# A change to a kernel

A Trainium2 kernel in raw Bass. Each change is traced through the code before it is run; then its result is given, and at the end why.

## The inputs

From the reference program:

~~~python
D_MODEL = 1024
BATCH = 1
SEQ = 512
DEPTH = 1
GRID_W = 64
CTX_LEN = 256
MIX_WIDTH = D_MODEL
POOL_WIDTH = MIX_WIDTH // 2
N_POOL_GROUPS = 4
POOL_GROUP_DIM = POOL_WIDTH // N_POOL_GROUPS
POOL_WINDOWS = (2, 4, 8, 16)
ATTN_WIDTH = MIX_WIDTH - POOL_WIDTH
N_HEADS = 8
HEAD_DIM = ATTN_WIDTH // N_HEADS
NA_KH = 8
NA_KW = 16
NA_QB = 16
NA_KB = 32
NA_NCB = GRID_W // NA_QB
D_FF = 4 * D_MODEL
N_MOD = 6
EPS = 1e-6
N_MEM = 256
MLA_HEADS = 4
QK_NOPE = 128
QK_ROPE = 64
QK_HEAD = QK_NOPE + QK_ROPE
V_HEAD = 128
Q_LORA = 384
KV_LORA = 256
ROPE_THETA = 10000.0
Q_BLOCK = 128
HG_HEADS = 4
HG_DK = 128
HG_DV = 128
HG_CHUNK = 64
MEM_HEADS = 4
MEM_HEAD_DIM = 128
MLA_WIDTH = MLA_HEADS * V_HEAD
HG_KWIDTH = HG_HEADS * HG_DK
HG_WIDTH = HG_HEADS * HG_DV
MEM_WIDTH = MEM_HEADS * MEM_HEAD_DIM
MIX_WIDTH_2 = MLA_WIDTH + HG_WIDTH + MEM_WIDTH
D_FF_2 = -(-8 * D_MODEL // (3 * 256)) * 256
IN_WIDTH = Q_LORA + KV_LORA + QK_ROPE + 2 * HG_KWIDTH + 2 * HG_WIDTH + MEM_WIDTH
def setup_inputs(seed=0):
    out = dict(first_inputs(seed))
    for name, value in second_inputs(seed + 1).items():
        if name != "x":
            out[name + "_2"] = value
    return out
def setup_inputs(seed=0):
    import zlib
    import numpy as np
    out = dict(_drawn_inputs(seed))
    spreads = {}
    factors = {'rpb': 8.0,
     'q_a_norm_2': 3.98,
     'mla_q_norm_2': 4.108,
     'mla_k_norm_2': 4.073,
     'hg_lb_logits_2': 8.0,
     'hg_out_norm_2': 4.307,
     'mem_q_norm_2': 3.57,
     'mla_out_norm_2': 3.622,
     'mem_out_norm_2': 3.83,
     'norm_ffn_2': 2.766}
    for name, (base, spread) in spreads.items():
        noise = np.random.default_rng([zlib.crc32(name.encode()), seed]).standard_normal(out[name].shape)
        drawn = base * np.exp(spread * noise) if base else spread * noise
        out[name] = __import__('jax').numpy.asarray(drawn.astype(out[name].dtype))
    for name, factor in factors.items():
        out[name] = (out[name] * factor).astype(out[name].dtype)
    return out
~~~

## The kernel

This version passes the check below. Parts that the changes do not touch are left out, as marked.

~~~python
from contextlib import ExitStack
import numpy as np
import concourse.bass as bass
from concourse import mybir
F32 = mybir.dt.float32
F32R = mybir.dt.float32r
U8 = mybir.dt.uint8
I32 = mybir.dt.int32
ALU = mybir.AluOpType
ACT = mybir.ActivationFunctionType
AX = mybir.AxisListType.X
EPS = 1e-6
NEG = -1e30
NRAW = 4
NHL = 3
AHEAD = 2
CB = 8
VEC = {}
def _vec_layout():
    at = 0
    for name, n in (("b_mod", 48), ("g_pre_mix", 8), ("g_post_mix", 8), ("g_pre_mlp", 8), ("g_post_mlp", 8),
                    ("pool_scale", 4), ("norm_mix_2", 8), ("norm_mem_2", 8), ("q_a_norm_2", 3),
                    ("kv_a_norm_2", 2), ("mla_q_n", 1), ("mla_q_r", 1), ("mla_k_n", 1), ("mla_k_r", 1),
                    ("lb0", 4), ("lb1", 4), ("hg_out_norm_2", 4), ("mem_q", 1), ("mem_k", 1),
                    ("mla_out_norm_2", 4), ("mem_out_norm_2", 4), ("norm_ffn_2", 8), ("cc", 16)):
        VEC[name] = (at, n)
        at += n
    return at
NVEC = _vec_layout()
O_ID, O_PERM, O_NA, O_CAUSAL, O_INVF, NCST = 0, 128, 256, 1024, 1152, 1153
def plan_weights():
    plan = []
    def tile(name, m, ks, raw=False):
        plan.extend((name, k, m, raw) for k in ks)
    def wide(name, m0, ks):
        plan.extend((name, k, m0 + j, False) for k in ks for j in range(4))
    for m in range(16):
        tile("w_mod", m, range(8), True)
    nxt = 16
    for m in range(12):
        tile("w_in", m, range(8))
        for _ in range(3 if m < 8 else 2):
            tile("w_mod", nxt, range(8), True)
            nxt += 1
    assert nxt == 48
    wide("w_in", 12, range(8))
    for m in range(8):
        tile("w_out", m, range(8))
    for half in range(2):
        for m in range(16):
            tile("w_mlp_in", 16 * half + m, range(8))
        for m in range(8):
            tile("w_mlp_out", m, range(16 * half, 16 * half + 16))
    for m in range(4):
        tile("w_mem_kv_2", m, range(8))
    wide("w_mem_kv_2", 4, range(8))
    for m in (22, 23, 24, 25):
        tile("w_in_2", m, range(8))
    for m in range(3):
        tile("w_in_2", m, range(8))
    for m in (4, 5, 0, 1, 2, 3):
        tile("w_uq_2", m, range(3))
    plan.extend([None] * 6)
    for m in range(3, 6):
        tile("w_in_2", m, range(8))
    for m in range(4):
        tile("w_ukv_2", m, range(2))
    wide("w_ukv_2", 4, range(2))
    for m in (6, 7, 8, 9, 10, 11, 12, 13, 18, 19, 20, 21):
        tile("w_in_2", m, range(8))
    wide("w_in_2", 14, range(8))
    for m in range(8):
        tile("w_out_2", m, range(12))
    for half in range(2):
        for m in range(11):
            tile("w_gate_2", 11 * half + m, range(8))
            tile("w_up_2", 11 * half + m, range(8))
        for m in range(8):
            tile("w_down_2", m, range(11 * half, 11 * half + 11))
    assert len(plan) % CB == 0
    for c in range(0, len(plan), CB):
        assert len({b[3] for b in plan[c:c + CB] if b}) == 1
    return plan
PLAN = plan_weights()
NCHUNK = len(PLAN) // CB
class Eng:
    def __init__(self, e, sem):
        self.e, self.sem, self.n, self.seen = e, sem, 0, {}
    def wait(self, *toks):
        for t in toks:
            if t is None:
                continue
            if isinstance(t, list):
                self.wait(*t)
                continue
            sem, val = t
            if self.seen.get(sem.name, 0) < val:
                self.e.wait_ge(sem, val)
                self.seen[sem.name] = val
    def sig(self, ins):
        self.n += 1
        ins.then_inc(self.sem, 1)
        return (self.sem, self.n)
class Slot:
    def __init__(self, ap):
        self.ap, self.free, self.held = ap, [], False
    def take(self):
        assert not self.held
        self.held = True
        return self.free
    def give(self, *toks):
        assert self.held
        self.held = False
        self.free = list(toks)
class Ring:
    def __init__(self, slots):
        self.slots, self.i = slots, 0
    def next(self):
        s = self.slots[self.i % len(self.slots)]
        self.i += 1
        return s
def build(nc, xt, xn, ctxt, memt, pos, wall, vec, cst, invc, hmask, rpbg, poolw, out, dbg=None):
    ctx = ExitStack()
    with ctx:
        uid = [0]
        def sb(stack, name, shape, dt=F32):
            uid[0] += 1
            return stack.enter_context(nc.sbuf_tensor(f"{name}_{uid[0]}", shape, dt))
        def sem(name):
            return ctx.enter_context(nc.semaphore(name))
        T = Eng(nc.tensor, sem("s_pe"))
        V = Eng(nc.vector, sem("s_dve"))
        A = Eng(nc.scalar, sem("s_act"))
        G = Eng(nc.gpsimd, sem("s_pool"))
        S = Eng(nc.sync, sem("s_sp"))
        def op(E, waits, ins):
            E.wait(*waits)
            return E.sig(ins(E.e))
        dsem = [0]
        def dma(E, waits, pairs):
            E.wait(*waits)
            dsem[0] += 1
            s = sem(f"s_dma{dsem[0]}")
            for dst, src in pairs:
                E.e.dma_start(dst, src).then_inc(s, 16)
            return (s, 16 * len(pairs))
        def view(ap, off, dims):
            return bass.AP(ap.tensor, ap.offset + off, [list(ap.ap[0])] + dims)
# ... lines 149 to 152 left out
        hH = sb(ctx, "hH", [128, 8, 512], F32R)
        hL = sb(ctx, "hL", [128, 8, 512], F32R)
        vecs = sb(ctx, "vecs", [128, NVEC])
        cs = sb(ctx, "cst", [128, NCST])
        ones = sb(ctx, "ones", [128, 128])
        eps = sb(ctx, "eps", [128, 1])
        mod = sb(ctx, "mod", [128, 48, 2])
        coef = sb(ctx, "coef", [128, 5, 8])
# ... lines 161 to 164 left out
        banks = [Slot(ctx.enter_context(nc.psum_tensor(f"bank{i}", [128, 512], F32))[:, :]) for i in range(8)]
        LIN = Ring(banks[0:4])
        SC = Ring(banks[4:7])
        PT = Ring(banks[2:4])
        OUTB = Ring(banks[0:2])
        STAT = banks[7]
        def vc(name, j=0):
            at = VEC[name][0] + j
            return vecs[:, at:at + 1]
        def vcs(name):
            at, n = VEC[name]
            return vecs[:, at:at + n]
        ident = cs[:, O_ID:O_ID + 128]
        perm = cs[:, O_PERM:O_PERM + 128]
        class Stream:
            def __init__(self):
                self.sems = [sem(f"s_raw{i}") for i in range(NRAW)]
                self.raw_free = [[] for _ in range(NRAW)]
                self.hl_free = [[] for _ in range(NHL)]
                self.loaded, self.ready, self.slot = {}, {}, {}
                self.issued = self.prepared = self.nsplit = self.at = 0
                self.last = [[] for _ in range(NCHUNK)]
            def is_raw(self, c):
                return PLAN[c * CB][3]
            def load(self, c):
                assert c == self.issued
                s = c % NRAW
                S.wait(*self.raw_free[s])
                nc.sync.dma_start(raw[s][:, :], wall[c]).then_inc(self.sems[s], 16)
                self.loaded[c] = (self.sems[s], 16 * (c // NRAW + 1))
                self.issued += 1
            def freed(self, c, toks):
                self.raw_free[c % NRAW] = toks
                self.freed_set.add(c)
                while self.issued < NCHUNK and (self.issued - NRAW) in self.freed_set:
                    self.load(self.issued)
            def begin(self):
                self.freed_set = set()
                for c in range(NRAW):
                    self.load(c)
            def prepare(self, c):
# ... lines 206 to 221 left out
                self.freed(c, [rounded, rest])
            def block(self, name, k, m, width=1):
                while PLAN[self.at] is None:
                    self.at += 1
                assert PLAN[self.at][:3] == (name, k, m), (PLAN[self.at], name, k, m)
                c, p = divmod(self.at, CB)
                self.at += width
                while self.prepared <= min(c + AHEAD, NCHUNK - 1) and self.can_prepare(c):
                    self.prepare(self.prepared)
                ends = self.at % CB == 0 or PLAN[self.at] is None
                lo, hi = p * 128, (p + width) * 128
                if self.is_raw(c):
                    return raw[c % NRAW][:, lo:hi], None, self.ready[c], c if ends else None
                h = self.slot[c]
                return wH[h][:, lo:hi], wL[h][:, lo:hi], self.ready[c], c if ends else None
            def can_prepare(self, c):
                p = self.prepared
                if p not in self.loaded:
                    assert p > c
                    return False
                if self.is_raw(p) or p == c:
                    return True
                return sum(not self.is_raw(x) for x in range(c, p + 1)) <= NHL
            def used(self, c, tok):
                if self.is_raw(c):
                    self.freed(c, [tok])
                else:
                    self.hl_free[self.slot[c]] = [tok]
        W = Stream()
        def products(o, w_h, w_l, x_h, x_l, first, last):
            nc.tensor.matmul(o, w_h, x_h, start=first, stop=False)
            nc.tensor.matmul(o, w_h, x_l, start=False, stop=False)
            return nc.tensor.matmul(o, w_l, x_h, start=False, stop=last)
        def linear(name, m, ks, xs, outs):
            tok = None
            for n, k in enumerate(ks):
                w_h, w_l, ready, ends = W.block(name, k, m)
                T.wait(ready)
                for x, o in zip(xs, outs):
                    x_h, x_l, xt_ = x(k)
                    T.wait(xt_)
                    mm = products(o, w_h, w_l, x_h, x_l, n == 0, n == len(ks) - 1)
                if ends is not None or n == len(ks) - 1:
                    tok = T.sig(mm)
                if ends is not None:
                    W.used(ends, tok)
            return tok
        def linear_rows(name, m0, ks, tiles, outs):
            for n, k in enumerate(ks):
                w_h, w_l, ready, ends = W.block(name, k, m0, 4)
                T.wait(ready)
                for x, o in zip(tiles, outs):
                    x_h, x_l, xt_ = x(k)
                    T.wait(xt_)
                    nc.tensor.matmul(o, x_h, w_h, start=n == 0, stop=False)
                    nc.tensor.matmul(o, x_h, w_l, start=False, stop=False)
                    mm = nc.tensor.matmul(o, x_l, w_h, start=False, stop=n == len(ks) - 1)
                if ends is not None or n == len(ks) - 1:
                    tok = T.sig(mm)
                if ends is not None:
                    W.used(ends, tok)
            return tok
        def rest_of(E, src, high, low, toks):
            return op(E, toks, lambda e: e.tensor_tensor(low, src, high.bitcast(F32), ALU.subtract))
        def split(src, high, low, toks, war=(), E1=None, E2=None):
            a = op(E1 or A, [*toks, *war],
                   lambda e: e.activation(high, src, ACT.Copy) if (E1 or A) is A else e.tensor_copy(high, src))
            b = rest_of(E2 or G, src, high, low, [*toks, a, *war])
            return [a, b]
        class Squares:
            def __init__(self, n, E=None):
                self.slot = acc.next()
                self.war = self.slot.take()
                self.n, self.tok, self.E = n, None, E or G
                self.ap = self.slot.ap[:, 0:n]
            def add(self, src, toks):
                if self.tok is None:
                    self.tok = op(A, [*toks, *self.war], lambda e: e.activation(self.ap, src, ACT.Square))
                    return self.tok
                t = tmp.next()
                war = t.take()
                q = t.ap[:, 0:self.n]
                a = op(A, [*toks, *war], lambda e: e.activation(q, src, ACT.Square))
                self.tok = op(self.E, [a, self.tok],
                              lambda e: e.tensor_tensor(self.ap, self.ap, q, ALU.add))
                t.give(self.tok)
                return a
        def inv_rms(parts, n, features):
            war = STAT.take()
            T.wait(*war)
            for i, (sq, rows, toks) in enumerate(parts):
                T.wait(*toks)
                mm = nc.tensor.matmul(STAT.ap[:, 0:n], ones[rows[0]:rows[1], :], sq,
                                      start=i == 0, stop=i == len(parts) - 1)
            summed = T.sig(mm)
            r = rsr.next()
            war = r.take()
            rs = r.ap[:, 0:n]
            ln = op(A, [summed, *war], lambda e: e.activation(rs, STAT.ap[:, 0:n], ACT.Ln,
                                                              bias=eps[:, 0:1], scale=1.0 / features))
            STAT.give(ln)
            ex = op(A, [ln], lambda e: e.activation(rs, rs, ACT.Exp, scale=-0.5))
            return r, rs, ex, summed
        def norm_tiles(srcs, rs, rs_tok, gain, dst, toks, war=(), shift=None):
            done = []
            for j, src in enumerate(srcs):
                t = tmp.next()
                tw = t.take()
                n = src.shape[-1]
                f = t.ap[:, 0:n]
                if shift is None:
                    a = op(V, [rs_tok, *toks[j], *tw], lambda e: e.scalar_tensor_tensor(
                        out=f, in0=src, scalar=gain(j), in1=rs, op0=ALU.mult, op1=ALU.mult))
                else:
                    a = op(V, [rs_tok, *toks[j], *tw], lambda e: e.tensor_tensor(f, src, rs, ALU.mult))
                    a = op(A, [a], lambda e: e.activation(f, f, ACT.Identity, bias=shift(j), scale=gain(j)))
                high, low = dst(j)
                if j % 2:
                    d = split(f, high, low, [a], war, V, G)
                else:
                    d = split(f, high, low, [a], war, A, V)
                t.give(*d)
                done.append(d)
            return done
        def attention(items, scale):
            P = Ring([Slot(sb(ast, "P", [128, 512])[:, :]) for _ in range(3)])
            PTs = Ring([Slot(sb(ast, "PTs", [128, 512])[:, :]) for _ in range(2)])
            st = [dict() for _ in items]
            def scores(i):
                it, b = items[i], SC.next()
                st[i]["bank"] = b
                T.wait(*b.take(), *it["toks"])
                for lhsT, rhs, c0, c1, first, last in it["s"]:
                    mm = nc.tensor.matmul(b.ap[:, c0:c1], lhsT, rhs, start=first, stop=last)
                st[i]["s"] = T.sig(mm)
            def softmax(i):
                it, b = items[i], st[i]["bank"]
                w = it["w"]
                ready = [st[i]["s"]]
                for c0, c1, term, tt in it["add"]:
                    o = b.ap[:, c0:c1]
                    if len(term.shape) == 3:
                        o = o.rearrange("p (a b) -> p a b", b=term.shape[-1])
                    ready = [op(V, [*ready, *tt], lambda e: e.tensor_tensor(o, o, term, ALU.add))]
                sm = small.next()
                war = sm.take()
                mx = op(V, [*ready, *war], lambda e: e.tensor_reduce(sm.ap[:, 0:1], b.ap[:, 0:w], AX, ALU.max,
                                                                     negate=True))
                if scale != 1.0:
                    mx = op(V, [mx], lambda e: e.tensor_scalar(sm.ap[:, 0:1], sm.ap[:, 0:1], scale, None,
                                                               ALU.mult))
                p = P.next()
                pw = p.take()
                ex = op(A, [mx, *pw], lambda e: e.activation(p.ap[:, 0:w], b.ap[:, 0:w], ACT.Exp,
                                                             bias=sm.ap[:, 0:1], scale=scale,
                                                             accum_out=sm.ap[:, 1:2]))
                b.give(ex, mx)
                rc = op(V, [ex], lambda e: e.reciprocal(sm.ap[:, 2:3], sm.ap[:, 1:2]))
                nm = op(G, [ex, rc], lambda e: e.tensor_scalar(p.ap[:, 0:w], p.ap[:, 0:w], sm.ap[:, 2:3],
                                                               None, ALU.mult))
                sm.give(nm, rc)
                st[i]["p"], st[i]["nm"] = p, nm
            def turn(i):
                it, p = items[i], st[i]["p"]
                w = it["w"]
                b = PT.next()
                T.wait(*b.take(), st[i]["nm"])
                for c in range(0, w, 128):
                    mm = nc.tensor.transpose(b.ap[:, c:c + 128], p.ap[:, c:c + 128], ident)
                tr = T.sig(mm)
                p.give(tr)
                q = PTs.next()
                qw = q.take()
                E = A if i % 2 else V
                cp = op(E, [tr, *qw], lambda e: e.activation(q.ap[:, 0:w], b.ap[:, 0:w], ACT.Copy)
                        if E is A else e.tensor_copy(q.ap[:, 0:w], b.ap[:, 0:w]))
                b.give(cp)
                st[i]["q"], st[i]["cp"] = q, cp
            def values(i):
                it, q = items[i], st[i]["q"]
                o, war = it["out"]()
                T.wait(st[i]["cp"], *war, *it["vtoks"])
                for n, v in enumerate(it["v"]):
                    mm = nc.tensor.matmul(o, v, q.ap[:, 128 * n:128 * n + 128], start=n == 0,
                                          stop=n == len(it["v"]) - 1)
                pv = T.sig(mm)
                q.give(pv)
                if it["after"]:
                    it["after"](pv)
            n = len(items)
            for i in range(n + 3):
                if i < n:
                    scores(i)
                    softmax(i)
                if 0 <= i - 2 < n:
                    turn(i - 2)
                if 0 <= i - 3 < n:
                    values(i - 3)
        t_vec = dma(S, [], [(vecs[:, :], vec)])
        st1 = ExitStack()
        hcH = sb(st1, "hcH", [128, 8, 256], F32R)
        hcL = sb(st1, "hcL", [128, 8, 256], F32R)
        xin = ExitStack()
        xq = sb(xin, "xq", [128, 8, 512])
        t_x = [dma(S, [], [(xq[:, 4 * i:4 * i + 4, :], xt[:, 4 * i:4 * i + 4, :])]) for i in range(2)]
        W.begin()
        t_cst = dma(A, [], [(cs[:, :], cst)])
        xc = sb(xin, "xc", [128, 8, 256])
        t_c = dma(A, [], [(xc[:, :, :], ctxt)])
        t_xn = dma(A, [], [(xT[:, :, :], xn)])
        t_one = op(V, [], lambda e: e.memset(ones[:, :], 1.0))
        t_eps = op(V, [], lambda e: e.memset(eps[:, :], EPS))
        T.wait(t_one)
        A.wait(t_eps)
        t_cc = op(A, [t_vec], lambda e: e.activation(vcs("cc"), vcs("cc"), ACT.Silu))
        nc.scalar.preload_act_table_set("natural_log_exp_and_others")
        V.wait(t_vec)
        G.wait(t_vec)
        cc = vcs("cc")
        def mod_tile(m, o):
            for k in range(8):
                w, _, ready, ends = W.block("w_mod", k, m)
                T.wait(ready, t_cc)
                mm = nc.tensor.matmul(o, w, cc[:, 2 * k:2 * k + 2], start=k == 0, stop=k == 7)
            tok = T.sig(mm)
            W.used(ends, tok)
            return tok
        def mod_out(m0, m1, b, tok):
            bm = vcs("b_mod")[:, m0:m1]
            return op(V, [tok], lambda e: e.tensor_tensor(
                mod[:, m0:m1, :], b.ap[:, 0:2 * (m1 - m0)].rearrange("p (m a) -> p m a", a=2),
                view(bm, 0, [[1, m1 - m0], [0, 2]]), ALU.add))
        sq = Squares(512, V)
        for j in range(8):
            sq.add(xq[:, j, :], [t_x[j // 4]])
        sqc = Squares(256, V)
        for j in range(8):
            sqc.add(xc[:, j, :], [t_c])
        r1, rs1, t_rs1, u1 = inv_rms([(sq.ap, (0, 128), [sq.tok])], 512, 1024)
        sq.slot.give(u1)
        r2, rs2, t_rs2, u2 = inv_rms([(sqc.ap, (0, 128), [sqc.tok])], 256, 1024)
        sqc.slot.give(u2)
        b = LIN.next()
        T.wait(*b.take())
        for m in range(16):
            tok = mod_tile(m, b.ap[:, 2 * m:2 * m + 2])
        t_mod = mod_out(0, 16, b, tok)
        b.give(t_mod)
        gp = vcs("g_pre_mix")
        t_co = op(V, [t_mod], lambda e: e.scalar_tensor_tensor(
            out=coef[:, 0, :], in0=mod[:, 8:16, 0], scalar=1.0, in1=gp, op0=ALU.add, op1=ALU.mult))
        t_co = op(V, [t_mod], lambda e: e.scalar_tensor_tensor(
            out=coef[:, 1, :], in0=mod[:, 8:16, 1], scalar=1.0, in1=gp, op0=ALU.add, op1=ALU.mult))
        A.wait(t_co)
        t_h = norm_tiles([xq[:, j, :] for j in range(8)], rs1, t_rs1, lambda j: coef[:, 0, j:j + 1],
                         lambda j: (hH[:, j, :], hL[:, j, :]), [[t_x[j // 4]] for j in range(8)],
                         shift=lambda j: mod[:, j, 0:1])
        r1.give(*t_h[-1], *t_h[-2])
        t_hc = norm_tiles([xc[:, j, :] for j in range(8)], rs2, t_rs2, lambda j: coef[:, 1, j:j + 1],
                          lambda j: (hcH[:, j, :], hcL[:, j, :]), [[t_c]] * 8,
                          shift=lambda j: mod[:, j, 1:2])
        r2.give(*t_hc[-1], *t_hc[-2])
        X = lambda k: (hH[:, k, :], hL[:, k, :], t_h[k])
        XC = lambda k: (hcH[:, k, :], hcL[:, k, :], t_hc[k])
        xin.close()
        stage = [(E.sem, E.n) for E in (V, A, G)]
        for E in (V, A, G):
# ... lines 489 to 494 left out
        vC = sb(st1, "vC", [128, 2, 512])
        pst = ExitStack()
        up = sb(pst, "up", [128, 4, 528])
        pa = Ring([Slot(sb(pst, "pa", [128, 528])[:, :]) for _ in range(2)])
        icn = sb(pst, "icn", [128, 4, 512])
        pw = sb(pst, "pw", [128, 4, 128])
        t_pw = dma(A, [], [(pw[:, :, :], poolw), (icn[:, :, :], invc.partition_broadcast(128))])
        t_pad = [op(G, [], lambda e: e.memset(up[:, :, 0:8], 0.0)),
                 op(G, [], lambda e: e.memset(up[:, :, 520:528], 0.0))]
        mb = banks[7]
        mb_m0 = 16
        nxt = 16
        t_mods = []
        T.wait(*mb.take())
        t_u, t_q, t_k = [], [], []
        for m in range(12):
            b = LIN.next()
            T.wait(*b.take())
            if m < 8:
                tok = linear("w_in", m, range(8), [X], [b.ap])
            else:
                b2 = LIN.next()
                T.wait(*b2.take())
                tok = linear("w_in", m, range(8), [X, XC], [b.ap, b2.ap[:, 0:256]])
# ... lines 519 to 523 left out
            elif m < 8:
                e_ = op(A, [tok], lambda e: e.activation(qT[:, m - 4, :], b.ap, ACT.Copy, scale=0.125))
                t_q.append(e_)
            else:
                e_ = op(A, [tok], lambda e: e.activation(kT[:, m - 8, :], b.ap, ACT.Copy))
                e2 = op(A, [tok], lambda e: e.activation(kcT[:, m - 8, :], b2.ap[:, 0:256], ACT.Copy))
                b2.give(e2)
                t_k.append([e_, e2])
            b.give(e_)
            for _ in range(3 if m < 8 else 2):
                tok = mod_tile(nxt, mb.ap[:, 2 * (nxt - mb_m0):2 * (nxt - mb_m0) + 2])
                nxt += 1
        t_mod2 = mod_out(16, 48, mb, tok)
        mb.give(t_mod2)
        vb = [banks[i] for i in (0, 1, 2, 3, 4, 5)]
        for b in vb:
            T.wait(*b.take())
        tl = [lambda k, i=i: (hH[:, k, 128 * i:128 * i + 128], hL[:, k, 128 * i:128 * i + 128], t_h[k])
              for i in range(4)]
        tl += [lambda k, i=i: (hcH[:, k, 128 * i:128 * i + 128], hcL[:, k, 128 * i:128 * i + 128], t_hc[k])
               for i in range(2)]
        t_proj = linear_rows("w_in", 12, range(8), tl, [b.ap for b in vb])
        t_v = []
        for i, b in enumerate(vb):
            dst = vE[:, i, :] if i < 4 else vC[:, i - 4, :]
            E = A if i % 2 else V
            e_ = op(E, [t_proj], lambda e: e.activation(dst, b.ap, ACT.Copy) if E is A
                    else e.tensor_copy(dst, b.ap))
            b.give(e_)
            t_v.append(e_)
        t_vo = dma(G, t_v[0:4], [(vO[64 * h:64 * h + 64, i, :], vE[64 - 64 * h:128 - 64 * h, i + h, :])
                                 for i in range(3) for h in range(2)])
        t_mix = [None] * 8
        for g, w in enumerate((2, 4, 8, 16)):
            cur, cw, L, step = up[:, g, :], [t_u[g], *t_pad], 528, 1
# ... lines 559 to 575 left out
            t2 = op(G, [t1], lambda e: e.tensor_tensor(t.ap, t.ap, up[:, g, 8:520], ALU.subtract))
            b = LIN.next()
            T.wait(*b.take(), t2, t_pw)
            tok = T.sig(nc.tensor.matmul(b.ap, pw[:, g, :], t.ap, start=True, stop=True))
            t.give(tok)
            t = tmp.next()
            e_ = op(A, [tok, *t.take()], lambda e: e.activation(t.ap, b.ap, ACT.Copy, scale=vc("pool_scale", g)))
            b.give(e_)
            d = split(t.ap, hH[:, g, :], hL[:, g, :], [e_], [t_proj])
            t.give(*d)
            t_mix[g] = d
        pst.close()
        stage = [(E.sem, E.n) for E in (T, V, A, G)]
        for E in (V, A, G):
            E.wait(*stage)
        ast = ExitStack()
        bra = Ring([Slot(sb(ast, "bra", [128, 720])) for _ in range(2)])
        bms = Ring([Slot(sb(ast, "bms", [128, 3, 256])) for _ in range(2)])
        bsem = sem("s_bias")
        bias_n = [0]
        BM = {}
        def bias(h):
            s = bra.next()
            G.wait(*s.take())
            for i in range(16):
                nc.gpsimd.dma_start(s.ap[8 * i:8 * i + 8, 0:713],
                                    bass.AP(rpbg.tensor, rpbg.offset + 945 * h + 15 * i, [[1, 8], [1, 713]])
                                    ).then_inc(bsem, 16)
            bias_n[0] += 256
            t_ld = (bsem, bias_n[0])
            m = bms.next()
            war = m.take()
            toks = []
            for n, j0 in enumerate((16, 8, 0)):
                src = s.ap[:, :].rearrange("p (j f) -> p j f", f=15)[:, 16 - j0:48 - j0, 0:8][:, ::-1, ::-1]
                toks.append(op(V, [t_ld, t_cst, *war], lambda e: e.tensor_tensor(
                    m.ap[:, n, :].rearrange("p (j f) -> p j f", f=8), src,
                    cs[:, O_NA + 256 * n:O_NA + 256 * n + 256].rearrange("p (j f) -> p j f", f=8), ALU.add)))
            s.give(*toks)
            BM[h] = (m, toks)
        items = []
        KS = (0, 64, 192, 256)
        state = {}
        for h in range(8):
            r0 = 64 * (h % 2)
            for nb in range(4):
                ks = KS[nb]
                s_ = [(qT[r0:r0 + 64, h // 2, 128 * nb:128 * nb + 128], kT[r0:r0 + 64, h // 2, ks:ks + 256],
                       0, 256, True, True),
                      (qT[r0:r0 + 64, h // 2, 128 * nb:128 * nb + 128], kcT[r0:r0 + 64, h // 2, :],
                       256, 512, True, True)]
                src = [(vE, ks // 128 + i) if ks % 128 == 0 else (vO, (ks - 64) // 128 + i) for i in range(2)]
                v_ = [a[:, i, 64 * h:64 * h + 64] for a, i in src]
                v_ += [vC[:, i, 64 * h:64 * h + 64] for i in range(2)]
                def out_(h=h, nb=nb, r0=r0):
                    war = []
                    if h % 2 == 0 and nb == 0:
                        state["o"] = OUTB.next()
                        war = state["o"].take()
                    return state["o"].ap[r0:r0 + 64, 128 * nb:128 * nb + 128], war
                def after_(pv, h=h, nb=nb):
                    if h % 2 == 0 or nb < 3:
                        return
                    b = state["o"]
                    t = tmp.next()
                    e_ = op(A, [pv, *t.take()], lambda e: e.activation(
                        t.ap.rearrange("p (r c) -> p c r", c=64), b.ap.rearrange("p (c r) -> p c r", r=8),
                        ACT.Copy))
                    b.give(e_)
                    d = split(t.ap, hH[:, 4 + h // 2, :], hL[:, 4 + h // 2, :], [e_], [t_proj])
                    t.give(*d)
                    t_mix[4 + h // 2] = d
                items.append(dict(s=s_, toks=[t_q[h // 2], *t_k[h // 2], t_cst], w=512, v=v_,
                                  vtoks=[*t_v, t_vo], out=out_, after=after_,
                                  add=None, h=h, n=(0, 1, 1, 2)[nb]))
        class Adds:
            def __init__(self, it, last):
                self.it, self.last = it, last
            def __iter__(self):
                h, n = self.it["h"], self.it["n"]
                if h not in BM:
                    bias(h)
                m, toks = BM[h]
                yield 0, 256, m.ap[:, n, :], toks
                if self.last:
                    m.give((V.sem, V.n))
        for i, it in enumerate(items):
            it["add"] = Adds(it, i % 4 == 3)
        attention(items, 1.0)
        ast.close()
        st1.close()
        def linear_out(name, ks, xs, dst, war):
            sq = Squares(512)
            toks = []
            for m in range(8):
                b = LIN.next()
                T.wait(*b.take())
                tok = linear(name, m, ks, [xs], [b.ap])
                e_ = op(A, [tok, *war], lambda e: e.activation(dst[:, m, :], b.ap, ACT.Copy))
                e2 = sq.add(b.ap, [tok])
                b.give(e_, e2)
                toks.append([e_])
            return toks, sq
        def add_norm(y, toks, sq, c, t_res):
            r, rs, t_rs, u = inv_rms([(sq.ap, (0, 128), [sq.tok])], 512, 1024)
            sq.slot.give(u)
            done = []
            for j in range(8):
                a = op(V, [t_rs, *toks[j]], lambda e: e.scalar_tensor_tensor(
                    out=y[:, j, :], in0=y[:, j, :], scalar=coef[:, c, j:j + 1], in1=rs, op0=ALU.mult,
                    op1=ALU.mult))
                done.append([op(V if j % 2 else G, [a, *t_res[j]],
                                lambda e: e.tensor_tensor(xT[:, j, :], xT[:, j, :], y[:, j, :], ALU.add))])
            r.give(a)
            return done
        st2 = ExitStack()
        y = sb(st2, "y", [128, 8, 512])
        stage = [(E.sem, E.n) for E in (T, V, A, G)] + [t_vo]
        for E in (T, V, A, G):
            E.wait(*stage)
        t_cg = op(V, [t_mod2], lambda e: e.tensor_tensor(coef[:, 2, :], mod[:, 16:24, 0], vcs("g_post_mix"), ALU.mult))
        t_cg = op(V, [t_mod2], lambda e: e.scalar_tensor_tensor(
            out=coef[:, 3, :], in0=mod[:, 32:40, 0], scalar=1.0, in1=vcs("g_pre_mlp"), op0=ALU.add, op1=ALU.mult))
        t_cg = op(V, [t_mod2], lambda e: e.tensor_tensor(coef[:, 4, :], mod[:, 40:48, 0], vcs("g_post_mlp"), ALU.mult))
        V.wait(t_cg)
        A.wait(t_cg)
        MX = lambda k: (hH[:, k, :], hL[:, k, :], t_mix[k])
        t_y, sq = linear_out("w_out", range(8), MX, y, [])
        t_wo = (T.sem, T.n)
        t_r = add_norm(y, t_y, sq, 2, [[t_xn]] * 8)
        def residual_norm(t_r, gain, shift, war, n=512):
            sq = Squares(512, V)
            for j in range(8):
                sq.add(xT[:, j, :], t_r[j])
            r, rs, t_rs, u = inv_rms([(sq.ap, (0, 128), [sq.tok])], 512, 1024)
            sq.slot.give(u)
            t = norm_tiles([xT[:, j, :] for j in range(8)], rs, t_rs, gain,
                           lambda j: (hH[:, j, :], hL[:, j, :]), t_r, war, shift)
            r.give(*t[-1], *t[-2])
            return t
        t_h = residual_norm(t_r, lambda j: coef[:, 3, j:j + 1], lambda j: mod[:, 24 + j, 0:1], [t_wo])
        bH = sb(st2, "bH", [128, 16, 512], F32R)
        bL = sb(st2, "bL", [128, 16, 512], F32R)
        t_b = [[] for _ in range(16)]
        t_free = []
        X = lambda k: (hH[:, k, :], hL[:, k, :], t_h[k])
        for half in range(2):
            for m in range(16):
                b = LIN.next()
                T.wait(*b.take())
                tok = linear("w_mlp_in", 16 * half + m, range(8), [X], [b.ap])
# ... lines 727 to 733 left out
            XB = lambda k: (bH[:, k - 16 * half, :], bL[:, k - 16 * half, :], t_b[k - 16 * half])
# ... lines 735 to 762 left out
        for E in (T, V, A, G, S):
# ... lines 764 to 769 left out
        X = lambda k: (hH[:, k, :], hL[:, k, :], t_h[k])
        XT = [lambda k, i=i: (hH[:, k, 128 * i:128 * i + 128], hL[:, k, 128 * i:128 * i + 128], t_h[k])
              for i in range(4)]
        def project(name, m, ks, xs, n=512):
            b = LIN.next()
            T.wait(*b.take())
            return b, linear(name, m, ks, [xs], [b.ap[:, 0:n]])
        def head_norm(dst, b, tok, gain, n, war=()):
            e_ = op(A, [tok, *war], lambda e: e.activation(dst, b.ap[:, 0:n], ACT.Copy))
            t = tmp.next()
            s_ = op(A, [tok, *t.take()], lambda e: e.activation(t.ap[:, 0:n], b.ap[:, 0:n], ACT.Square))
            b.give(e_, s_)
            r, rs, t_rs, u = inv_rms([(t.ap[:, 0:n], (0, 128), [s_])], n, 128)
            t.give(u)
            d = op(V, [t_rs, e_], lambda e: e.scalar_tensor_tensor(out=dst, in0=dst, scalar=gain, in1=rs,
                                                                   op0=ALU.mult, op1=ALU.mult))
            r.give(d)
            return d
        def group_out(o4, toks, gain, m0):
            sq = Squares(512, V)
            for j in range(4):
                sq.add(o4[:, j, :], toks[j])
            r, rs, t_rs, u = inv_rms([(sq.ap, (0, 128), [sq.tok])], 512, 512)
            sq.slot.give(u)
            t = norm_tiles([o4[:, j, :] for j in range(4)], rs, t_rs, lambda j: vc(gain, j),
                           lambda j: (mix[m0][0][:, j, :], mix[m0][1][:, j, :]), toks)
            r.give(*t[-1], *t[-2])
            t_m[m0:m0 + 4] = t
# ... lines 798 to 800 left out
        ast = sm_
# ... lines 802 to 806 left out
        sq = Squares(256, V)
# ... lines 808 to 814 left out
        XM = lambda k: (hmH[:, k, :], hmL[:, k, :], t_hm[k])
        XMT = [lambda k, i=i: (hmH[:, k, 128 * i:128 * i + 128], hmL[:, k, 128 * i:128 * i + 128], t_hm[k])
# ... lines 817 to 824 left out
        tok = linear_rows("w_mem_kv_2", 4, range(8), XMT, [b.ap for b in vb])
# ... lines 826 to 832 left out
        for E in (V, A, G):
# ... lines 834 to 842 left out
            def out_(m=m):
                def f(nb):
                    war = []
                    if nb == 0:
                        st["o"] = OUTB.next()
                        war = st["o"].take()
                    return st["o"].ap[:, 128 * nb:128 * nb + 128], war
                return f
            def after_(nb):
                def f(pv):
                    if nb < 3:
                        return
                    b = st["o"]
                    e_ = op(A, [pv], lambda e: e.activation(o4[:, m, :], b.ap, ACT.Copy))
                    b.give(e_)
                    tl[m] = [e_]
                return f
            return out_(), after_
        t_oM = [None] * 4
        items = []
# ... lines 863 to 874 left out
        for E in (T, V, A, G, S):
# ... lines 876 to 879 left out
        ast = sl
# ... lines 881 to 885 left out
        war = [tp[0].take(), tp[1].take()]
# ... lines 887 to 889 left out
        TWO_PI = 6.283185307179586
# ... lines 891 to 893 left out
        MAGIC = 12582912.0
        LIM = 3.1415925
# ... lines 896 to 910 left out
        nc.scalar.preload_act_table_set("natural_log_exp_and_others")
        def rope(dst, tok):
            b = LIN.next()
            T.wait(*b.take(), tok, t_cst)
            sw = T.sig(nc.tensor.matmul(b.ap, perm, dst, start=True, stop=True))
            t = tmp.next()
            x1 = op(V, [sw, t_sin, *t.take()], lambda e: e.tensor_tensor(t.ap, b.ap, sinT[:, :], ALU.mult))
            b.give(x1)
            x2 = op(V, [sw, t_cos], lambda e: e.tensor_tensor(dst, dst, cosT[:, :], ALU.mult))
            x3 = op(V, [x1, x2], lambda e: e.tensor_tensor(dst, dst, t.ap, ALU.add))
            t.give(x3)
            return x3
# ... lines 923 to 942 left out
        CQ = lambda k: (cH[:, k, :], cL[:, k, :], t_c[k])
# ... lines 944 to 970 left out
        for E in (V, A, G):
# ... lines 972 to 979 left out
        CK = lambda k: (cH[:, k, :], cL[:, k, :], t_c[k])
        b, tok = project("w_in_2", 5, range(8), X)
# ... lines 982 to 1003 left out
        tok = linear_rows("w_ukv_2", 4, range(2),
                          [lambda k, i=i: (cH[:, k, 128 * i:128 * i + 128], cL[:, k, 128 * i:128 * i + 128], t_c[k])
                           for i in range(4)], [b.ap for b in vb])
# ... lines 1007 to 1013 left out
        for E in (V, A, G):
# ... lines 1015 to 1017 left out
        items = []
# ... lines 1019 to 1034 left out
        for E in (T, V, A, G, S):
# ... lines 1036 to 1087 left out
        tok = t_proj = linear_rows("w_in_2", 14, range(8), XT, [b.ap for b in vb])
# ... lines 1089 to 1094 left out
        PX = Ring([Slot(sb(sg, "PX", [128, 2, 512])) for _ in range(1)])
        AA = Ring([Slot(sb(sg, "AA", [128, 512])) for _ in range(2)])
        EE = Ring([Slot(sb(sg, "EE", [128, 512])) for _ in range(3)])
        KX = Ring([Slot(sb(sg, "KX", [128, 512])) for _ in range(1)])
        SS = Ring([Slot(sb(sg, "SS", [128, 3, 128])) for _ in range(1)])
# ... lines 1100 to 1108 left out
            def level(l, lhs, rhs, toks):
                b = LIN.next()
                T.wait(*b.take(), *toks)
                for c in range(4):
                    mm = nc.tensor.matmul(b.ap[:, 128 * c:128 * c + 128], lhs[:, 128 * c:128 * c + 128],
                                          rhs[:, 128 * c:128 * c + 128], start=True, stop=True)
                tok = T.sig(mm)
                t = op(V, [tok, t_a, t_hm8], lambda e: e.copy_predicated(four(aa.ap[:, :]), msk(l), four(b.ap)))
                b.give(t)
                return tok, t
# ... lines 1119 to 1193 left out
        for E in (T, V, A, G, S):
# ... lines 1195 to 1197 left out
        MM = lambda k: (mix[k // 4 * 4][0][:, k % 4, :], mix[k // 4 * 4][1][:, k % 4, :], t_m[k])
# ... lines 1199 to 1206 left out
        for E in (V, A, G):
# ... lines 1208 to 1211 left out
        X = lambda k: (hH[:, k, :], hL[:, k, :], t_h[k])
# ... lines 1213 to 1215 left out
        for half in range(2):
# ... lines 1217 to 1227 left out
            XB = lambda k: (bH[:, k - 11 * half, :], bL[:, k - 11 * half, :], t_b[k - 11 * half])
# ... lines 1229 to 1267 left out
def _feature_major(a):
    return np.ascontiguousarray(a.T.reshape(-1, 128, a.shape[0]).transpose(1, 0, 2))
def _columns(v):
    return np.ascontiguousarray(v).reshape(-1, 128).T
# ... lines 1272 to 1303 left out
    rpbg = np.ascontiguousarray(rp[:, ::-1, ::-1]).reshape(8, 945)
# ... lines 1305 to 1311 left out
def kernel(**inputs):
    import concourse.bacc as bacc
    from concourse.bass_utils import run_bass_kernel_spmd as run
    nc = bacc.Bacc("TRN2", target_bir_lowering=False, num_devices=1)
    arrays = _arrays({k: np.asarray(v) for k, v in inputs.items()})
    aps = {k: nc.dram_tensor(f"in_{k}", a.shape, mybir.dt.from_np(a.dtype), kind="ExternalInput").ap()
           for k, a in arrays.items()}
    out = nc.dram_tensor("out_x", (128, 8, 512), F32, kind="ExternalOutput").ap()
    build(nc, *aps.values(), out)
    r = run(nc, [{f"in_{k}": a for k, a in arrays.items()}], core_ids=[0])
    y = r.results[0]["out_x"]
    return np.ascontiguousarray(y.transpose(1, 0, 2).reshape(1024, 512).T)[None]
~~~

## The check

Each version is built for the chip and then run in the instruction-level simulator with its race detector on. The run must end, and the outputs must be finite and agree with the reference within bounds. A version can fail by a data race, a semaphore race, a deadlock, NaN or inf, wrong values, a read of memory that it has not written, or a refusal by the build. The simulator fills memory that was never written with NaN and refuses most reads of bytes that still belong to an earlier tile.

## Change 1, to the kernel above

~~~diff
--- before.py
+++ after.py
@@ -36,16 +36,20 @@
         plan.extend((name, k, m0 + j, False) for k in ks for j in range(4))
     for m in range(16):
         tile("w_mod", m, range(8), True)
-    nxt = 16
+    late = iter([(sec, k) for sec in range(2, 6) for k in range(8)])
+    def mod_rows():
+        sec, k = next(late)
+        plan.extend(("w_mod", k, 8 * sec + j, True) for j in range(8))
     for m in range(12):
         tile("w_in", m, range(8))
-        for _ in range(3 if m < 8 else 2):
-            tile("w_mod", nxt, range(8), True)
-            nxt += 1
-    assert nxt == 48
+        mod_rows()
     wide("w_in", 12, range(8))
+    for _ in range(16):
+        mod_rows()
     for m in range(8):
         tile("w_out", m, range(8))
+        if m < 4:
+            mod_rows()
     for half in range(2):
         for m in range(16):
             tile("w_mlp_in", 16 * half + m, range(8))
@@ -248,6 +252,31 @@
                 else:
                     self.hl_free[self.slot[c]] = [tok]
         W = Stream()
+        macc = sb(ctx, "macc", [128, 1024])
+        late = dict(n=0, tok=None, war=None, out=[None] * 6)
+        cc = vcs("cc")
+        def mod_rows():
+            sec, k = 2 + late["n"] // 8, late["n"] % 8
+            late["n"] += 1
+            w, _, ready, ends = W.block("w_mod", k, 8 * sec, 8)
+            ck = cc[:, 2 * k:2 * k + 1]
+            if k == 0:
+                t = op(V, [ready, t_cc, late["war"]], lambda e: e.tensor_scalar(macc[:, :], w, ck, None, ALU.mult))
+            else:
+                t = op(V, [ready, late["tok"]], lambda e: e.scalar_tensor_tensor(
+                    out=macc[:, :], in0=w, scalar=ck, in1=macc[:, :], op0=ALU.mult, op1=ALU.add))
+            late["tok"] = t
+            W.used(ends, t)
+            if k == 7:
+                T.wait(*STAT.take(), t)
+                for j in range(8):
+                    mm = nc.tensor.matmul(STAT.ap[:, j:j + 1], macc[:, 128 * j:128 * j + 128], ones[:, 0:1],
+                                          start=True, stop=True)
+                late["war"] = T.sig(mm)
+                d = op(V, [late["war"]], lambda e: e.tensor_tensor(
+                    mod[:, 8 * sec:8 * sec + 8, 0], STAT.ap[:, 0:8], vcs("b_mod")[:, 8 * sec:8 * sec + 8], ALU.add))
+                STAT.give(d)
+                late["out"][sec] = d
         def products(o, w_h, w_l, x_h, x_l, first, last):
             nc.tensor.matmul(o, w_h, x_h, start=first, stop=False)
             nc.tensor.matmul(o, w_h, x_l, start=False, stop=False)
@@ -343,7 +372,7 @@
                 t.give(*d)
                 done.append(d)
             return done
-        def attention(items, scale):
+        def attention(items, scale, tick=None):
             P = Ring([Slot(sb(ast, "P", [128, 512])[:, :]) for _ in range(3)])
             PTs = Ring([Slot(sb(ast, "PTs", [128, 512])[:, :]) for _ in range(2)])
             st = [dict() for _ in items]
@@ -377,7 +406,7 @@
                                                              accum_out=sm.ap[:, 1:2]))
                 b.give(ex, mx)
                 rc = op(V, [ex], lambda e: e.reciprocal(sm.ap[:, 2:3], sm.ap[:, 1:2]))
-                nm = op(G, [ex, rc], lambda e: e.tensor_scalar(p.ap[:, 0:w], p.ap[:, 0:w], sm.ap[:, 2:3],
+                nm = op(V, [ex, rc], lambda e: e.tensor_scalar(p.ap[:, 0:w], p.ap[:, 0:w], sm.ap[:, 2:3],
                                                                None, ALU.mult))
                 sm.give(nm, rc)
                 st[i]["p"], st[i]["nm"] = p, nm
@@ -392,7 +421,7 @@
                 p.give(tr)
                 q = PTs.next()
                 qw = q.take()
-                E = A if i % 2 else V
+                E = A if i % 4 else V
                 cp = op(E, [tr, *qw], lambda e: e.activation(q.ap[:, 0:w], b.ap[:, 0:w], ACT.Copy)
                         if E is A else e.tensor_copy(q.ap[:, 0:w], b.ap[:, 0:w]))
                 b.give(cp)
@@ -417,6 +446,8 @@
                     turn(i - 2)
                 if 0 <= i - 3 < n:
                     values(i - 3)
+                if tick:
+                    tick(i)
         t_vec = dma(S, [], [(vecs[:, :], vec)])
         st1 = ExitStack()
         hcH = sb(st1, "hcH", [128, 8, 256], F32R)
@@ -437,7 +468,6 @@
         nc.scalar.preload_act_table_set("natural_log_exp_and_others")
         V.wait(t_vec)
         G.wait(t_vec)
-        cc = vcs("cc")
         def mod_tile(m, o):
             for k in range(8):
                 w, _, ready, ends = W.block("w_mod", k, m)
@@ -457,14 +487,14 @@
         sqc = Squares(256, V)
         for j in range(8):
             sqc.add(xc[:, j, :], [t_c])
+        b = LIN.next()
+        T.wait(*b.take())
+        for m in range(16):
+            tok = mod_tile(m, b.ap[:, 2 * m:2 * m + 2])
         r1, rs1, t_rs1, u1 = inv_rms([(sq.ap, (0, 128), [sq.tok])], 512, 1024)
         sq.slot.give(u1)
         r2, rs2, t_rs2, u2 = inv_rms([(sqc.ap, (0, 128), [sqc.tok])], 256, 1024)
         sqc.slot.give(u2)
-        b = LIN.next()
-        T.wait(*b.take())
-        for m in range(16):
-            tok = mod_tile(m, b.ap[:, 2 * m:2 * m + 2])
         t_mod = mod_out(0, 16, b, tok)
         b.give(t_mod)
         gp = vcs("g_pre_mix")
@@ -501,11 +531,6 @@
         t_pw = dma(A, [], [(pw[:, :, :], poolw), (icn[:, :, :], invc.partition_broadcast(128))])
         t_pad = [op(G, [], lambda e: e.memset(up[:, :, 0:8], 0.0)),
                  op(G, [], lambda e: e.memset(up[:, :, 520:528], 0.0))]
-        mb = banks[7]
-        mb_m0 = 16
-        nxt = 16
-        t_mods = []
-        T.wait(*mb.take())
         t_u, t_q, t_k = [], [], []
         for m in range(12):
             b = LIN.next()
@@ -530,11 +555,7 @@
                 b2.give(e2)
                 t_k.append([e_, e2])
             b.give(e_)
-            for _ in range(3 if m < 8 else 2):
-                tok = mod_tile(nxt, mb.ap[:, 2 * (nxt - mb_m0):2 * (nxt - mb_m0) + 2])
-                nxt += 1
-        t_mod2 = mod_out(16, 48, mb, tok)
-        mb.give(t_mod2)
+            mod_rows()
         vb = [banks[i] for i in (0, 1, 2, 3, 4, 5)]
         for b in vb:
             T.wait(*b.take())
@@ -591,18 +612,24 @@
         ast = ExitStack()
         bra = Ring([Slot(sb(ast, "bra", [128, 720])) for _ in range(2)])
         bms = Ring([Slot(sb(ast, "bms", [128, 3, 256])) for _ in range(2)])
-        bsem = sem("s_bias")
+        bsem = [sem("s_bias0"), sem("s_bias1")]
         bias_n = [0]
         BM = {}
+        loaded = {}
+        def bias_load(h):
+            r = bra.next()
+            S.wait(*r.take())
+            bias_n[0] += 16
+            nc.sync.dma_start(r.ap[:, 0:713].rearrange("(i q) z -> i q z", q=8),
+                              bass.AP(rpbg.tensor, rpbg.offset + 945 * h, [[15, 16], [1, 8], [1, 713]])
+                              ).then_inc(bsem[h % 2], 16)
+            loaded[h] = (r, (bsem[h % 2], 16 * (h // 2 + 1)))
         def bias(h):
-            s = bra.next()
-            G.wait(*s.take())
-            for i in range(16):
-                nc.gpsimd.dma_start(s.ap[8 * i:8 * i + 8, 0:713],
-                                    bass.AP(rpbg.tensor, rpbg.offset + 945 * h + 15 * i, [[1, 8], [1, 713]])
-                                    ).then_inc(bsem, 16)
-            bias_n[0] += 256
-            t_ld = (bsem, bias_n[0])
+            if h == 0:
+                bias_load(0)
+            s, t_ld = loaded[h]
+            if h < 7:
+                bias_load(h + 1)
             m = bms.next()
             war = m.take()
             toks = []
@@ -661,10 +688,10 @@
                     m.give((V.sem, V.n))
         for i, it in enumerate(items):
             it["add"] = Adds(it, i % 4 == 3)
-        attention(items, 1.0)
+        attention(items, 1.0, lambda i: mod_rows() if i % 2 == 0 and i < 32 else None)
         ast.close()
         st1.close()
-        def linear_out(name, ks, xs, dst, war):
+        def linear_out(name, ks, xs, dst, war, tick=None):
             sq = Squares(512)
             toks = []
             for m in range(8):
@@ -675,6 +702,8 @@
                 e2 = sq.add(b.ap, [tok])
                 b.give(e_, e2)
                 toks.append([e_])
+                if tick:
+                    tick(m)
             return toks, sq
         def add_norm(y, toks, sq, c, t_res):
             r, rs, t_rs, u = inv_rms([(sq.ap, (0, 128), [sq.tok])], 512, 1024)
@@ -693,15 +722,16 @@
         stage = [(E.sem, E.n) for E in (T, V, A, G)] + [t_vo]
         for E in (T, V, A, G):
             E.wait(*stage)
-        t_cg = op(V, [t_mod2], lambda e: e.tensor_tensor(coef[:, 2, :], mod[:, 16:24, 0], vcs("g_post_mix"), ALU.mult))
-        t_cg = op(V, [t_mod2], lambda e: e.scalar_tensor_tensor(
+        MX = lambda k: (hH[:, k, :], hL[:, k, :], t_mix[k])
+        t_y, sq = linear_out("w_out", range(8), MX, y, [], lambda m: mod_rows() if m < 4 else None)
+        t_wo = (T.sem, T.n)
+        t_cg = op(V, late["out"][2:], lambda e: e.tensor_tensor(coef[:, 2, :], mod[:, 16:24, 0], vcs("g_post_mix"),
+                                                               ALU.mult))
+        t_cg = op(V, [], lambda e: e.scalar_tensor_tensor(
             out=coef[:, 3, :], in0=mod[:, 32:40, 0], scalar=1.0, in1=vcs("g_pre_mlp"), op0=ALU.add, op1=ALU.mult))
-        t_cg = op(V, [t_mod2], lambda e: e.tensor_tensor(coef[:, 4, :], mod[:, 40:48, 0], vcs("g_post_mlp"), ALU.mult))
+        t_cg = op(V, [], lambda e: e.tensor_tensor(coef[:, 4, :], mod[:, 40:48, 0], vcs("g_post_mlp"), ALU.mult))
         V.wait(t_cg)
         A.wait(t_cg)
-        MX = lambda k: (hH[:, k, :], hL[:, k, :], t_mix[k])
-        t_y, sq = linear_out("w_out", range(8), MX, y, [])
-        t_wo = (T.sem, T.n)
         t_r = add_norm(y, t_y, sq, 2, [[t_xn]] * 8)
         def residual_norm(t_r, gain, shift, war, n=512):
             sq = Squares(512, V)
~~~

### Trace

1. Hunks in order.
 - `plan_weights`: late `w_mod` weights become 32 row chunks of 8 blocks (12 among `w_in`, 16 after the wide part, 4 among `w_out`).
 - New `macc` [128, 1024] F32 (4 KiB) and `mod_rows`, touching raw chunks, `cc`, STAT (bank 7) and `mod[:, 16:48, 0]`.
 - `attention`: a `tick`; `nm` moves from G to V; the copy engine becomes `i % 4`.
 - Both `inv_rms` calls move after the 16 `mod_tile` calls.
 - The `mb` accumulation in bank 7 and `mod_out(16, 48, ...)` are removed.
 - `bias`: sixteen DMAs on gpsimd become one on sync, with two semaphores and prefetch of the next head into `bra`.
 - `linear_out` gets a tick; the `coef` 2..4 ops move behind it.

2. Plan against consumption. Chunks 0..15 are the early `w_mod` tiles, 16..39 alternate `w_in` and row chunks, 40..43 are the wide `w_in`, and 44..59 are rows. The calls number 12, then i = 0, 2, ..., 30 (16), then m = 0..3 (4), which is 32. Sections 2..5 times k 0..7 is also 32. First trip: `W.block("w_mod", 0, 16, 8)` meets plan entry ("w_mod", 0, 16) with p = 0, and `at` reaches a multiple of 8, so `ends` = c. Last: sec 5, k 7, m 40, after `w_out` tile 3. Every chunk is uniform in `raw`. The plan asserts hold.

3. Does preparation run dry or overwrite a split slot? Chunk c needs c-4 freed, and all chunks before c are used by then. With c raw, at most two split chunks lie in c..c+2, so the third split back is already used. `can_prepare` closes this. The body of `prepare` is partly left out.

4. `mod_rows` arithmetic. `macc` sums w times `cc[:, 2k]` per partition over k. The matmul with `ones[:, 0:1]` then sums partitions into column j. Only modulation column 0 is read later for sections 2..5 (`mod[:, 16:24, 0]`, `mod[:, 24 + j, 0:1]`, and so on). Each matmul has `start=True`; clearing bits leaves earlier columns' data intact, as the Trainium skill's PSUM page says. The values agree.

5. `mod_rows` ordering. k = 0 waits `ready`, `t_cc`, `late["war"]`; k > 0 waits the previous V token; T waits `t`; the bias add waits `late["war"]`; STAT is given `d`. A later `inv_rms` waits `d` through `STAT.take()`. The freed raw slot carries V's token, and `load` makes S wait on it before the next increment of that raw semaphore. Operands are F32 in SBUF starting at partition 0 with a [128, 1] scalar, and only one PSUM input in `d`. Legal and ordered.

6. Moved `inv_rms`. `sq` and `sqc` stay held across the `mod_tile` calls and are released by `u1` and `u2`. STAT is not used by `mod_tile`. All waits name tokens already emitted, so no cycle arises from the move.

7. `nm` on V waits `[ex, rc]`, and `turn` waits `nm` on T; `sm.give(nm, rc)` follows. The copy choice still waits `[tr, *qw]`. These stay ordered. The moved `coef` ops wait `late["out"][2:]`, and `V.wait(t_cg)`, `A.wait(t_cg)` precede `add_norm`. Closed.

8. Bias semaphores. Head h uses `bsem[h % 2]` and value 16 * (h // 2 + 1): head 0 gives 16, head 2 gives 32, head 7 gives 64. Head 2's load waits V's reads of head 0 through `r.take()`, and those waited for 16. One load per semaphore is in flight.

9. Who orders the first bias DMA against the memory it writes? `pst.close()` releases `up`, `pa`, `icn`, `pw`; then `ast` allocates `bra` first. By nested context allocation it takes the start of the released region. `up` is 4*528*4 = 8448 bytes; the two `bra` slots are 2880 bytes each, so bytes 0..5759 cover `up` groups 0, 1 and part of 2. The barrier is `for E in (V, A, G): E.wait(*stage)`. It holds V, A and G, and in the old code the load went out on `nc.gpsimd` after `G.wait(*s.take())`, behind it. The new code has `S.wait(*r.take())` with `free` = [], thus no wait, then `nc.sync.dma_start`. S is not in that barrier.

10. Might S be held by its weight loads? While chunk 41 is current, chunk 43 is prepared and freed, and loads reach 47. Loads 44..47 wait on the split tokens of chunks 40..43, all emitted inside `linear_rows("w_in", 12, ...)`. Load 48 needs chunk 44 freed, which happens at `tick(0)`, after `softmax(0)` has called `bias(0)`. So before `bias_load(0)` S has waited on nothing emitted in the pool loop. That loop comes later, and its G operation reads `up[:, g, 8:520]` for g = 0..3. `bias_load(1)` is emitted right behind with an equally empty wait list. Both DMA writes are unordered with these reads of `up`. The consumer's wait on `t_ld` orders only V's later reading of `bra`, not the start of the write.

11. Does the race actually overlap in time? S has nothing else to wait for once the wide chunks are split, while G, T and A still go through four pool groups. The DMA can land during the loop. The overlap is likely, not merely formal.

12. Shape of the bias DMA. The destination `rearrange("(i q) z -> i q z", q=8)` gives a non-leading dim q stepping whole partitions. The Trainium skill's DMA page says such an SBUF pattern builds but applies the later step inside the partition's row, so data lands in unrelated bytes. Taken that way, q = 7 writes about 20 KB past the start of the partition's row, over `bms` and the P slots, and leaves most `bra` partitions unwritten. Whether the simulator follows this or reads flat is not shown. Either reading leaves the write of step 10 unordered. The source pattern [15,16],[1,8],[1,713] itself equals the old offsets 15i + q.

13. End of attention: the last load, head 7, is read by V in `bias(7)`, so later tiles over the old region are safe behind the T, V, A, G stage. Space grows by 4 KiB and the total cannot be formed from the printed lines.

14. Weighing: the plan, the row accumulation and the moved work hold together. The sync-queue bias load into released `up` memory has no ordering wait on any schedule, and it is met at the start of attention, before any value comparison. The DMA pattern of step 12 is a second, later risk toward wrong values or NaN. The forecast is a data race between the first bias DMAs and the pool stage's accesses.

Verdict before the run: it fails with a data race (chance of passing: 6 in 100).

### Result

The version was refused by the build.

~~~text
AssertionError: Cannot rearrange SBTensorHandle or PSumTensorHandle across different partitions
  line 390, in softmax: for c0, c1, term, tt in it["add"]:
  line 684, in __iter__: bias(h)
  line 629, in bias: bias_load(0)
  line 623, in bias_load: nc.sync.dma_start(r.ap[:, 0:713].rearrange("(i q) z -> i q z", q=8),
~~~

## Trying a fix

Step 12 named this pattern: the message's line 623 views `r.ap[:, 0:713]` as (i q), splitting its partitions, and the build refuses it. Sixteen eight-partition copies supply the same bytes, totalling 256 per head. Step 9's missing `S` wait needs its own mending, since these copies reach it.

~~~diff
--- before.py
+++ after.py
@@ -608,5 +608,5 @@
         pst.close()
         stage = [(E.sem, E.n) for E in (T, V, A, G)]
-        for E in (V, A, G):
+        for E in (V, A, G, S):
             E.wait(*stage)
         ast = ExitStack()
@@ -621,8 +621,9 @@
             S.wait(*r.take())
             bias_n[0] += 16
-            nc.sync.dma_start(r.ap[:, 0:713].rearrange("(i q) z -> i q z", q=8),
-                              bass.AP(rpbg.tensor, rpbg.offset + 945 * h, [[15, 16], [1, 8], [1, 713]])
-                              ).then_inc(bsem[h % 2], 16)
-            loaded[h] = (r, (bsem[h % 2], 16 * (h // 2 + 1)))
+            for i in range(16):
+                nc.sync.dma_start(r.ap[8 * i:8 * i + 8, 0:713],
+                                  bass.AP(rpbg.tensor, rpbg.offset + 945 * h + 15 * i, [[1, 8], [1, 713]])
+                                  ).then_inc(bsem[h % 2], 16)
+            loaded[h] = (r, (bsem[h % 2], 256 * (h // 2 + 1)))
         def bias(h):
             if h == 0:
~~~

Each destination now slices partitions directly, as the original bias load did, and the wait totals run 256 to 1024 on each semaphore. `S` passes the pool barrier before writing `bra`; the barrier names only tokens already emitted, so no cycle arises. Two loads stay in flight on separate semaphores. Remaining risks are the 4 KiB of `macc` in later allocations and a left-out use of removed names. A pass is more likely than not. Chance of passing: 77 in 100.

The patched version passed the check.

The pass confirms that the sliced destinations build and that the counts up to 1024 hold, though the patched version was not run on a chip. The patch cures the fault and gives up the single copy per head. Adding `S` to the barrier follows from the code, but no run tested it alone; it takes from the first bias loads the overlap with the pool stage, whose memory they reuse. The line `bias_n[0] += 16` now feeds nothing printed.

## Why change 1 failed

The deciding rule comes from the build: a rearrange of a view of an `SBTensorHandle` or `PSumTensorHandle` may not split its partition dim. The Trainium skill's DMA page gives the underlying one, that a DMA takes the partition of its SBUF side from dim 0 alone. Before the change each copy sliced eight partitions directly and kept them in dim 0.

The race behind the refusal was never run as a failure. Its rule is that a write into reused SBUF has to be ordered after the last accesses of the old tiles; `E.wait(*stage)`, run for G, gave that to the old loads.

On a chip. The build refuses this version, so no program exists and nothing reaches a chip.

The trace in hindsight. Step 12 reached the right expression but took the DMA page's "builds" as settled for this builder. It asked how the bytes would be addressed, not whether the call would be accepted. Step 14 then ranked this as "a second, later risk", though a refusal while building comes before any race.

Steps 9 to 11 describe a race that no run showed. The printed code supports it: `for E in (V, A, G)` leaves S out, and the first two `S.wait(*r.take())` are empty. The patched version adds S to that barrier; its pass is consistent with the argument but does not prove it.

Step 10 has a slip. The splits of chunks 40 and 41 are emitted while chunks 38 and 39 are current, in the twelve-tile loop, not inside `linear_rows`. Its conclusion is unchanged.

Step 12 has another. By the printed sizes `bra`, `bms` and `P` end at byte 18048, so a write 7 * 2880 = 20160 bytes on lies in `PTs` and beyond. For the first slot, q = 2 to 6 are the ones that would meet `bms` and `P`.

To carry over. When several DMAs into slices of SBUF partitions are merged into one, check whether the new on-chip view splits the partition dim. A doubt whether the builder accepts the view ranks ahead of any race, because a refused version never runs.
